# A change to a kernel

A Trainium2 kernel in Tile for eight cores. Each change is traced through the code before it is run; then its result is given, and at the end why.

## The inputs

From the reference program:

~~~python
D_MODEL = 2048
BATCH = 1
SEQ = 512
DEPTH = 2
SB_HEADS = 8
SB_HEAD_DIM = 128
SB_WIDTH = SB_HEADS * SB_HEAD_DIM
POOL_WINDOWS = (2, 4, 8, 16)
POOL_GROUPS = len(POOL_WINDOWS)
POOL_WIDTH = D_MODEL - SB_WIDTH
POOL_GROUP_DIM = POOL_WIDTH // POOL_GROUPS
MIX_WIDTH = SB_WIDTH + POOL_WIDTH
EVEN_IN = 4 * SB_WIDTH + 2 * POOL_WIDTH
BLOCK_Q = 128
RWKV_HEAD_DIM = 64
RWKV_HEADS = D_MODEL // RWKV_HEAD_DIM
DECAY_LORA = 96
ICLR_LORA = 96
GN_EPS = 64e-5
L2_EPS = 1e-12
LN_EPS = 1e-5
DEEPNORM_ALPHA = (2 * DEPTH) ** 0.25
DEEPNORM_BETA = (8 * DEPTH) ** -0.25
N_EVEN = (DEPTH + 1) // 2
N_ODD = DEPTH // 2
kernel_name = "hybrid_stickbreak_pool_rwkv7"
_drawn_inputs = setup_float32
def setup_float32(seed: int = 0) -> dict:
    key = jax.random.key(0)
    ks = list(jax.random.split(key, 32))
    f32 = jnp.float32
    def nrm(i, shape, scale):
        return scale * jax.random.normal(ks[i], shape, f32)
    def unif(i, shape, lo, hi):
        return jax.random.uniform(ks[i], shape, f32, lo, hi)
    D = D_MODEL
    H, N = RWKV_HEADS, RWKV_HEAD_DIM
    return {
        'x': nrm(0, (BATCH, SEQ, D), 1.0),
        'ev_w_in': nrm(1, (N_EVEN, D, EVEN_IN), D ** -0.5),
        'ev_w_pool': nrm(2, (N_EVEN, POOL_GROUPS, POOL_GROUP_DIM, POOL_GROUP_DIM), POOL_GROUP_DIM ** -0.5),
        'ev_pool_scale': 1.0 + nrm(3, (N_EVEN, POOL_WIDTH), 0.1),
        'ev_w_out': nrm(4, (N_EVEN, MIX_WIDTH, D), DEEPNORM_BETA * MIX_WIDTH ** -0.5),
        'od_mu': unif(5, (N_ODD, 6, D), 0.0, 1.0),
        'od_w_r': nrm(6, (N_ODD, D, D), D ** -0.5),
        'od_w_k': nrm(7, (N_ODD, D, D), D ** -0.5),
        'od_w_v': nrm(8, (N_ODD, D, D), D ** -0.5),
        'od_w_g': nrm(9, (N_ODD, D, D), D ** -0.5),
        'od_w0': unif(10, (N_ODD, D), -6.0, 1.0),
        'od_w1': nrm(11, (N_ODD, D, DECAY_LORA), D ** -0.5),
        'od_w2': nrm(12, (N_ODD, DECAY_LORA, D), 0.5 * DECAY_LORA ** -0.5),
        'od_a0': nrm(13, (N_ODD, D), 0.1),
        'od_a1': nrm(14, (N_ODD, D, ICLR_LORA), D ** -0.5),
        'od_a2': nrm(15, (N_ODD, ICLR_LORA, D), 0.5 * ICLR_LORA ** -0.5),
        'od_k_k': 0.85 + nrm(16, (N_ODD, D), 0.05),
        'od_k_a': 1.0 + nrm(17, (N_ODD, D), 0.05),
        'od_r_k': nrm(18, (N_ODD, H, N), 0.1),
        'od_gn_w': 1.0 + nrm(19, (N_ODD, D), 0.05),
        'od_gn_b': nrm(20, (N_ODD, D), 0.02),
        'od_w_o': nrm(21, (N_ODD, D, D), DEEPNORM_BETA * D ** -0.5),
        'ln_g': 1.0 + nrm(22, (DEPTH, D), 0.02),
        'ln_b': nrm(23, (DEPTH, D), 0.02),
    }
def setup_float32(seed=0):
    import zlib
    import numpy as np
    out = dict(_drawn_inputs(seed))
    spreads = {}
    factors = {'ev_pool_scale': 4.506,
     'od_w1': 8.0,
     'od_w2': 8.0,
     'od_a0': 8.0,
     'od_k_k': 38.881,
     'od_k_a': 6.398,
     'od_gn_w': 7.106,
     'od_gn_b': 26.939}
    for name, (base, spread) in spreads.items():
        noise = np.random.default_rng([zlib.crc32(name.encode()), seed]).standard_normal(out[name].shape)
        drawn = base * np.exp(spread * noise) if base else spread * noise
        out[name] = __import__('jax').numpy.asarray(drawn.astype(out[name].dtype))
    for name, factor in factors.items():
        out[name] = (out[name] * factor).astype(out[name].dtype)
    return out
def setup_inputs():
    return {k: jnp.asarray(v).astype(jnp.bfloat16) for k, v in setup_float32(0).items()}
~~~

## The kernel

This version passes the check below. Parts that the changes do not touch are left out, as marked.

~~~python
import math
from collections import deque
from contextlib import ExitStack
from concourse import mybir
import concourse.bass as bass
BF = mybir.dt.bfloat16
F32 = mybir.dt.float32
I32 = mybir.dt.int32
I16 = mybir.dt.int16
ACT = mybir.ActivationFunctionType
ALU = mybir.AluOpType
RG = [list(range(8))]
ALPHA = 4.0 ** 0.25
LN_EPS = 1e-5
GN_EPS = 64e-5
C0 = math.exp(-0.5) / 2.0
ds = bass.ds
CORES = ("core_a", "core_b", "hbm")
def input_shard_spec():
    spec = {
        "ev_w_pool": (None, ("core_a", "core_b"), None, "hbm"),
        "ev_pool_scale": (None, CORES),
        "ev_w_out": (None, None, CORES),
        "od_mu": (None, None, CORES),
        "od_w1": (None, CORES, None),
        "od_a1": (None, CORES, None),
        "od_w2": (None, None, CORES),
        "od_a2": (None, None, CORES),
        "od_r_k": (None, CORES, None),
        "ln_g": (None, CORES),
        "ln_b": (None, CORES),
    }
    for n in ("od_w_r", "od_w_k", "od_w_v", "od_w_g", "od_w_o"):
        spec[n] = (None, None, CORES)
    for n in ("od_w0", "od_a0", "od_k_k", "od_k_a", "od_gn_w", "od_gn_b"):
        spec[n] = (None, CORES)
    return spec
def bc(ap, n):
    p, f = ap.shape
    return ap.unsqueeze(1).to_broadcast([p, n, f])
def kernel(tc, ins, outs):
    nc = tc.nc
    pid = nc.partition_id()
    V, S, G, T = nc.vector, nc.scalar, nc.gpsimd, nc.tensor
    with ExitStack() as es:
        cst = es.enter_context(tc.sbuf_pool(name="cst", bufs=1))
        ps = es.enter_context(tc.psum_pool(name="ps", bufs=1))
        def pt(dtype=F32, tag="ps", bufs=4):
            return ps.tile([128, 512] if dtype == F32 else [128, 1024], dtype, tag=tag, bufs=bufs, name="pst")
        def pj():
            return pt(F32, "pj", 4)
        def ag(o, i, stream):
            with tc.collective(replica_groups=RG, shared_outs=[o], sems=1, stream=stream) as cc:
                (r,) = cc.sems
                n = cc.remote_dma_broadcast_einops(o, i, remote_sem=r, repeat="R p f -> S p R f")
                cc.wait_inc(r, n, acquire=[o])
        def a2a(o, i, stream):
            with tc.collective(replica_groups=RG, shared_outs=[o], sems=1, stream=stream) as cc:
                (r,) = cc.sems
                n = cc.remote_dma_broadcast_einops(o, i, remote_sem=r, rearrange="R p S f -> S p R f")
                cc.wait_inc(r, n, acquire=[o])
        l0 = tc.sbuf_pool(name="l0", bufs=1)
        p0 = l0.__enter__()
        cnt = p0.tile([128, 16], F32, name="cnt")
        G.iota(cnt[:], pattern=[[1, 16]], base=1, channel_multiplier=0, allow_small_or_imprecise_dtypes=True)
        x = ins["x"][0]
        xr = cst.tile([128, 4, 2048], BF, tag="b0", name="xr")
        xview = x.rearrange("(a p) d -> p a d", p=128)
        win = ins["ev_w_in"][0].rearrange("(k p) n -> p k n", p=128)
        w4 = cst.tile([128, 4, 16, 128], BF, tag="b1", name="w4")
        wq, wk, wv, wga = [w4[:, i] for i in range(4)]
        wu = p0.tile([128, 16, 256], BF, name="wu")
        wgb = p0.tile([128, 16, 128], BF, name="wgb")
        grp = pid // 2
        def ldx(j):
            nc.sync.dma_start(out=xr[:, :, 512 * j:512 * j + 512], in_=xview[:, :, 512 * j:512 * j + 512])
        ldx(0)
        ldx(1)
        nc.sync.dma_start(out=wq, in_=win[:, :, ds(pid * 128, 128)])
        ldx(2)
        nc.sync.dma_start(out=wk, in_=win[:, :, ds(pid * 128 + 1024, 128)])
        ldx(3)
        nc.sync.dma_start(out=wv, in_=win[:, :, ds(pid * 128 + 2048, 128)])
        nc.sync.dma_start(out=wu[:], in_=win[:, :, ds(grp * 256 + 4096, 256)])
        nc.sync.dma_start(out=wga, in_=win[:, :, ds(pid * 128 + 3072, 128)])
        nc.sync.dma_start(out=wgb[:], in_=win[:, :, ds(pid * 128 + 5120, 128)])
        prow = cst.tile([32, 128], BF, name="prow")
        V.memset(prow[:], 0.0)
        rows = {}
        nrow = [0]
        def prm(name, src, n):
            rows[name] = nrow[0]
            nc.sync.dma_start(out=prow[nrow[0]:nrow[0] + n, :], in_=src)
            nrow[0] += n
        prm("mu", ins["od_mu"][0].rearrange("m (a f) -> (m a) f", a=2), 12)
        for nm in ["od_w0", "od_a0", "od_k_k", "od_k_a", "od_gn_w", "od_gn_b"]:
            prm(nm, ins[nm][:, :].rearrange("o (a f) -> (o a) f", a=2), 2)
        prm("od_r_k", ins["od_r_k"][0].flatten().rearrange("(a f) -> a f", a=2), 2)
        prm("g0", ins["ln_g"][0:1].rearrange("o (a f) -> (o a) f", a=2), 2)
        prm("b0", ins["ln_b"][0:1].rearrange("o (a f) -> (o a) f", a=2), 2)
        prm("ps", ins["ev_pool_scale"][0:1, :], 1)
        wpool = p0.tile([128, 2, 128], BF, name="wpool")
        nc.sync.dma_start(out=wpool[:], in_=ins["ev_w_pool"][0][0].rearrange("(i p) d -> p i d", p=128))
        gb = cst.tile([128, 2, 2, 256], BF, name="gb")
        for i, nm in enumerate(["ln_g", "ln_b"]):
            nc.sync.dma_start(out=gb[:, i, :, :], in_=ins[nm][:, :].unsqueeze(0).to_broadcast([128, 2, 256]))
        ident = cst.tile([128, 128], BF, name="ident")
        onesb = cst.tile([128, 128], BF, name="onesb")
        nones = cst.tile([128, 128], BF, name="nones")
        ntri = cst.tile([128, 128], BF, name="ntri")
        V.memset(onesb[:], 1.0)
        V.memset(nones[:], -1.0)
        G.affine_select(out=ident[:], in_=onesb[:], pattern=[[-1, 128]], compare_op=ALU.is_equal, fill=0.0, base=0, channel_multiplier=1)
        G.affine_select(out=ntri[:], in_=nones[:], pattern=[[-1, 128]], compare_op=ALU.is_ge, fill=0.0, base=0, channel_multiplier=1)
        xo = cst.tile([128, 4, 256], BF, name="xo")
        nc.sync.dma_start(out=xo[:], in_=xview[:, :, ds(pid * 256, 256)])
        wout = cst.tile([128, 16, 256], BF, tag="wo", name="wout")
        nc.sync.dma_start(out=wout[:], in_=ins["ev_w_out"][0].rearrange("(k p) n -> p k n", p=128))
        w1 = cst.tile([128, 2, 2, 96], BF, name="w1")
        nc.sync.dma_start(out=w1[:, 0, :, :], in_=ins["od_w1"][0].rearrange("(a p) n -> p a n", p=128))
        nc.sync.dma_start(out=w1[:, 1, :, :], in_=ins["od_a1"][0].rearrange("(a p) n -> p a n", p=128))
        w2 = cst.tile([96, 2, 256], BF, name="w2")
        nc.sync.dma_start(out=w2[:, 0, :], in_=ins["od_w2"][0])
        nc.sync.dma_start(out=w2[:, 1, :], in_=ins["od_a2"][0])
        wl = {}
        def ldw(eng, nm, tag=None):
            wl[nm] = cst.tile([128, 16, 256], BF, tag=tag or "t_" + nm, name="t_" + nm)
            eng.dma_start(out=wl[nm][:], in_=ins[nm][0].rearrange("(k p) n -> p k n", p=128))
        ldw(nc.sync, "od_w_k")
        tab = p0.tile([128, 8, 4], F32, name="tab")
        V.memset(tab[:], 0.0)
# ... lines 132 to 135 left out
        gsel = p0.tile([128, 4], F32, name="gsel")
# ... lines 137 to 140 left out
        xT = cst.tile([128, 16, 512], BF, tag="b2", name="xT")
        def trx(kt):
            pq = pt(BF)
            for a in range(4):
                T.transpose(pq[:, 128 * a:128 * a + 128], xr[:, a, 128 * kt:128 * kt + 128], ident[:])
            if kt % 2 == 0:
                V.tensor_copy(xT[:, kt, :], pq[:, 0:512])
            else:
                S.copy(xT[:, kt, :], pq[:, 0:512])
        oq = pj()
        ok = pj()
        def qk(o, w, r):
            for kt in r:
                T.matmul(o[:], w[:, kt, :], xT[:, kt, :], start=(kt == 0), stop=(kt == 15))
# ... lines 155 to 164 left out
        qT = p0.tile([128, 512], BF, name="qT")
        S.activation(qT[:], oq[:], ACT.Copy, scale=128.0 ** -0.5)
        qk(ok, wk, range(12, 16))
        kT = p0.tile([128, 512], BF, name="kT")
        V.tensor_copy(kT[:], ok[:])
        def proj(w, c0=0):
            o = pj()
            for kt in range(16):
                T.matmul(o[:], w[:, kt, c0:c0 + 128], xT[:, kt, :], start=(kt == 0), stop=(kt == 15))
            return o
        vv = p0.tile([128, 4, 128], BF, name="vv")
        vt0 = p0.tile([128, 512], BF, name="vt0")
# ... lines 177 to 183 left out
        sp = p0.tile([128, 4, 512], BF, name="sp")
# ... lines 185 to 192 left out
        pooled = p0.tile([128, 2, 512], BF, name="pooled")
        def pool_group(i):
            uo = proj(wu, 128 * i)
            u = p0.tile([128, 512], F32, name="u")
            acc = p0.tile([128, 512], F32, name="accA")
            acc2 = p0.tile([128, 512], F32, name="accB")
# ... lines 199 to 211 left out
        wt = p0.tile([128, 4, 512], BF, name="wt")
# ... lines 213 to 222 left out
        mo = p0.tile([128, 2, 512], BF, name="mo")
        th = p0.tile([128, 512], F32, name="th")
        sg = p0.tile([128, 2, 512], F32, name="sg")
# ... lines 226 to 232 left out
        mixT = [p0.tile([128, 8, 512], BF, name="mixT%d" % i) for i in range(2)]
# ... lines 234 to 236 left out
        par = cst.tile([128, 32], F32, name="par")
        V.tensor_copy(par[:], pp[:, 0:32])
        def pc(name, j=0):
            r = rows[name] + j
            return par[:, r:r + 1]
        def mu(m, j):
            return pc("mu", 2 * m + j)
        der = cst.tile([128, 32], F32, name="der")
        nder = [0]
        def derive(name, n, *args):
            k = nder[0]
            nder[0] += n
            r = rows[name]
            V.tensor_scalar(der[:, k:k + n], par[:, r:r + n], *args)
            return [der[:, k + i:k + i + 1] for i in range(n)]
        (psh,) = derive("ps", 1, 0.5, None, ALU.mult)
        gbp = proj(wgb)
        mx = pj()
        for i in range(2):
            T.matmul(mx[:], wpool[:, i, :], pooled[:, i, :], start=(i == 0), stop=(i == 1))
        th2 = p0.tile([128, 512], F32, name="th2")
        S.activation(th2[:], gbp[:], ACT.Tanh, scale=0.5)
        V.scalar_tensor_tensor(sg[:, 1, :], th2[:], 1.0, gbp[:], ALU.add, ALU.mult)
        V.scalar_tensor_tensor(mo[:, 1, :], mx[:], psh, sg[:, 1, :], ALU.mult, ALU.mult)
        with tc.manual_schedule(engines={mybir.EngineType.Pool}):
            ag(mixT[1][:], mo[:, 1, :], "b")
            ldw(G, "od_w_v")
            ldw(G, "od_w_r")
        w0h = derive("od_w0", 2, 0.5, None, ALU.mult)
        a0h = derive("od_a0", 2, 0.5, None, ALU.mult)
        kah = derive("od_k_a", 2, 0.5, None, ALU.mult)
        kac = derive("od_k_a", 2, -0.5, 1.0, ALU.mult, ALU.add)
        nkk = derive("od_k_k", 2, -0.5, None, ALU.mult)
        gwh = derive("od_gn_w", 2, 0.5, None, ALU.mult)
        gbh = derive("od_gn_b", 2, 0.5, None, ALU.mult)
        gneps = cst.tile([128, 1], F32, name="gneps")
        G.memset(gneps[:], GN_EPS)
        w1m = cst.tile([128, 2, 2, 96], BF, name="w1m")
        w1s = cst.tile([128, 2, 2, 96], BF, name="w1s")
        for i, m in enumerate([1, 4]):
            for j in range(2):
                V.tensor_scalar(w1m[:, i, j, :], w1[:, i, j, :], mu(m, j), None, ALU.mult)
                V.tensor_tensor(w1s[:, i, j, :], w1[:, i, j, :], w1m[:, i, j, :], ALU.subtract)
        bones = cst.tile([128, 128], BF, name="bones")
        boneh = cst.tile([128, 128], BF, name="boneh")
        bonem = cst.tile([128, 128], BF, name="bonem")
        cmat = cst.tile([128, 128], BF, name="cmat")
        for t, v in ((bones, 1.0), (boneh, 0.5), (bonem, 1.0 / 64)):
            G.memset(t[:], 0.0)
            G.memset(t[0:64, 0:64], v)
            G.memset(t[64:128, 64:128], v)
        V.tensor_tensor(cmat[:], ident[:], bonem[:], ALU.subtract)
        ones32 = cst.tile([128, 128], F32, name="ones32")
        G.memset(ones32[:], 1.0)
        ip = cst.tile([128, 32], I32, name="ip")
        jf = cst.tile([128, 32], I32, name="jf")
        G.iota(ip[:], pattern=[[0, 32]], base=0, channel_multiplier=1)
        G.iota(jf[:], pattern=[[1, 32]], base=0, channel_multiplier=0)
        V.tensor_scalar(ip[:], ip[:], 31, None, ALU.bitwise_and)
        gtl = cst.tile([128, 2, 32], F32, name="gtl")
# ... lines 297 to 299 left out
        yy = cst.tile([128, 2, 32], F32, name="yy")
        for i in range(2):
            V.tensor_tensor(yy[:, i, :], ip[:], gtl[:, i, :], ALU.mult)
        Ip = cst.tile([128, 32], BF, name="Ip")
        V.tensor_scalar(Ip[:], ip[:], 0, None, ALU.is_equal)
        mstr = cst.tile([128, 32], I16, name="mstr")
        V.tensor_scalar(mstr[:], yy[:, 1, :], 1.0, None, ALU.is_ge)
        ge = cst.tile([128, 6, 32], F32, name="ge")
        lvlL = cst.tile([128, 5, 32], I16, name="lvlL")
        for k in range(6):
            V.tensor_scalar(ge[:, k, :], yy[:, 0, :], float(2 ** k), None, ALU.is_ge)
        V.tensor_tensor(lvlL[:], ge[:, 0:5, :], ge[:, 1:6, :], ALU.subtract)
        lvU0 = cst.tile([128, 32], I16, name="lvU0")
        V.tensor_scalar(ge[:, 0, :], yy[:, 1, :], 2.0, None, ALU.is_ge)
        V.tensor_tensor(lvU0[:], mstr[:], ge[:, 0, :], ALU.subtract)
        NTb = [cst.tile([128, 8, 128], BF, name="NTb%d" % j) for j in range(2)]
        mstrb = cst.tile([128, 32], BF, name="mstrb")
        V.tensor_copy(mstrb[:], mstr[:])
        NTp = [cst.tile([128, 8, 32], BF, name="NTp%d" % j) for j in range(2)]
        Tp = [cst.tile([128, 8, 32], BF, name="Tp%d" % j) for j in range(2)]
        TTp = [cst.tile([128, 8, 32], BF, name="TTp%d" % j) for j in range(2)]
        T11 = [cst.tile([64, 8, 64], BF, name="T11%d" % j) for j in range(2)]
        TT = [cst.tile([128, 8, 128], BF, name="TT%d" % j) for j in range(2)]
# ... lines 323 to 327 left out
        def warm(n, rhs):
            o = pj()
            for i in range(n):
                T.matmul(o[:, 0:rhs.shape[1]], ident[:], rhs, start=True, stop=True)
        def out_proj_ln(pool, nm, phases, w, resid, stream):
            yp = [pt() for _ in range(4)]
            nph = len(phases)
            for ph, kts in enumerate(phases):
                last = ph == nph - 1
                def mm(a, i, f, k):
                    T.matmul(yp[a][:, 0:256], f(a), w[:, k, :], start=(ph == 0 and i == 0), stop=(last and i == len(kts) - 1))
                if last:
                    for a in range(4):
                        for i, (f, k) in enumerate(kts):
                            mm(a, i, f, k)
                else:
                    for i, (f, k) in enumerate(kts):
                        for a in range(4):
                            mm(a, i, f, k)
            s = pool.tile([128, 4, 256], F32, tag="lp", name=nm + "s")
            st = pool.tile([128, 8], F32, name=nm + "st")
            junk = pool.tile([128, 256], BF, name=nm + "junk")
            for a in range(4):
                V.scalar_tensor_tensor(s[:, a, :], resid[:, a, :], ALPHA, yp[a][:, 0:256], ALU.mult, ALU.add, accum_out=st[:, a:a + 1])
                S.activation(junk[:], s[:, a, :], ACT.Square, accum_out=st[:, 4 + a:5 + a])
            sta = pool.tile([128, 8, 8], F32, name=nm + "sta")
            ag(sta[:], st[:], stream)
            tot = pool.tile([128, 8], F32, name=nm + "tot")
            V.tensor_reduce(tot[:], sta[:].rearrange("p r f -> p f r"), mybir.AxisListType.X, ALU.add)
            V.tensor_scalar(tot[:], tot[:], 1.0 / 2048, None, ALU.mult)
            m2 = pool.tile([128, 4], F32, name=nm + "m2")
            V.tensor_tensor(m2[:], tot[:, 0:4], tot[:, 0:4], ALU.mult)
            V.scalar_tensor_tensor(m2[:], tot[:, 4:8], LN_EPS, m2[:], ALU.add, ALU.subtract)
            rs = pool.tile([128, 4], F32, name=nm + "rs")
            S.activation(rs[:], m2[:], ACT.Abs_reciprocal_sqrt)
            return s, tot, rs, junk
        phases = [[((lambda a, r=r, i=i: mixT[i][:, r, 128 * a:128 * a + 128]), 8 * i + r) for r in range(8)] for i in range(2)]
        s0, tot0, rs0, junk0 = out_proj_ln(p0, "y0", phases, wout, xo, "c")
        warm(24, junk0[:])
        xn = cst.tile([128, 4, 256], BF, name="xn")
        pq2 = [pt(BF) for _ in range(2)]
        for a in range(4):
            V.tensor_scalar(xn[:, a, :], s0[:, a, :], tot0[:, a:a + 1], rs0[:, a:a + 1], ALU.subtract, ALU.mult)
            for j in range(2):
                T.transpose(pq2[j][:, 128 * a:128 * a + 128], xn[:, a, 128 * j:128 * j + 128], ident[:])
        xc = cst.tile([128, 2, 512], BF, name="xc")
        xx = cst.tile([128, 2, 512], BF, name="xx")
        for j in range(2):
            if j == 0:
                S.activation(xc[:, j, :], pq2[j][:, 0:512], ACT.Identity, scale=pc("g0", j), bias=pc("b0", j))
            else:
                V.tensor_scalar(xc[:, j, :], pq2[j][:, 0:512], pc("g0", j), pc("b0", j), ALU.mult, ALU.add)
            V.tensor_tensor(xx[:, j, 1:512], xc[:, j, 0:511], xc[:, j, 1:512], ALU.subtract)
            V.tensor_scalar(xx[:, j, 0:1], xc[:, j, 0:1], -1.0, None, ALU.mult)
        l0.__exit__(None, None, None)
        p1 = es.enter_context(tc.sbuf_pool(name="l1", bufs=1))
        lp = p1.tile([128, 8, 2, 64], F32, tag="lp", name="lp")
        G.memset(lp[96:128, :, :, :], 0.0)
        for i in range(2):
            h = pt()
            for j in range(2):
                T.matmul(h[0:96, :], w1s[:, i, j, :], xc[:, j, :], start=(j == 0), stop=False, skip_group_check=True)
                T.matmul(h[0:96, 1:512], w1m[:, i, j, :], xc[:, j, 0:511], start=False, stop=(j == 1), skip_group_check=True)
            S.copy(lp[0:96, :, i, :], h[0:96, :].rearrange("p (s t) -> p s t", s=8))
        lr = cst.tile([128, 8, 128], F32, tag="lr", name="lr")
        gath = {}
        mks = {}
        def mix(nm, m):
            mk = p1.tile([128, 2, 512], BF, tag="mk", bufs=4, name="mk_" + nm)
            for j in range(2):
                V.tensor_scalar(mk[:, j, :], xx[:, j, :], mu(m, j), None, ALU.mult)
                V.tensor_tensor(mk[:, j, :], mk[:, j, :], xc[:, j, :], ALU.add)
            mks[nm] = mk
        def ag2(o, i, stream):
            with tc.collective(replica_groups=RG, shared_outs=[o], sems=2, stream=stream) as cc:
                n = [cc.remote_dma_broadcast_einops(o[:, j], i[:, j, :], remote_sem=cc.sems[j], repeat="R p f -> S p R f") for j in range(2)]
                for j in range(2):
                    cc.wait_inc(cc.sems[j], n[j], acquire=[o[:, j]])
        def mix_ag(nm, stream, tag):
            gath[nm] = cst.tile([128, 2, 8, 512], BF, tag=tag, name="g_" + nm)
            ag2(gath[nm][:], mks[nm][:], stream)
        ls = p1.tile([128, 128], F32, name="ls")
        lh = p1.tile([128, 128], BF, name="lh")
        lha = cst.tile([128, 8, 128], BF, name="lha")
        pool_order = tc.manual_schedule(engines={mybir.EngineType.Pool})
        pool_order.__enter__()
        mix("k", 2)
        gath["k"] = cst.tile([128, 2, 8, 512], BF, tag="b0", name="g_k")
        ag(gath["k"][:, 0], mks["k"][:, 0, :], "e0")
        a2a(lr[:], lp[:].rearrange("p s i t -> p s (i t)"), "d")
        ag(gath["k"][:, 1], mks["k"][:, 1, :], "e1")
        V.tensor_reduce(ls[:], lr[:].rearrange("p r f -> p f r"), mybir.AxisListType.X, ALU.add)
        S.activation(lh[:, 0:64], ls[:, 0:64], ACT.Tanh)
        V.tensor_copy(lh[:, 64:128], ls[:, 64:128])
        ag(lha[:], lh[:], "d")
        mix("v", 3)
        mix_ag("v", "f", "b1")
        mix("r", 0)
        mix_ag("r", "g", "b2")
        mix("g", 5)
        x1r = cst.tile([128, 4, 256], F32, name="x1r")
        def lora(i, j):
            h = pt()
            T.matmul(h[:], w2[:, i, 128 * j:128 * j + 128], lha[0:96, :, 64 * i:64 * i + 64], start=True, stop=True)
            return h
        def f2(nm, dt=F32, tag=None):
            return p1.tile([128, 2, 512], dt, tag=tag or nm, name=nm)
        def c4(ap):
            return ap.rearrange("p (c t) -> p c t", c=4)
        cs = p1.tile([128, 2, 4, 129], F32, name="cs")
        ep = p1.tile([128, 2, 4, 129], F32, name="ep")
# ... lines 439 to 443 left out
        dg = p1.tile([128, 2, 3, 128], BF, name="dg")
        def projT(nm, j, o, r):
            w = wl["od_w_" + nm]
            g = gath[nm]
            for i in r:
                T.matmul(o[:], w[:, 2 * (i % 8) + i // 8, 128 * j:128 * j + 128], g[:, i // 8, i % 8, :], start=(i == 0), stop=(i == 15))
        kp = [pj(), pj()]
        kq2 = [p1.tile([128, 512], BF, tag="kq2%d" % j, name="kq2%d" % j) for j in range(2)]
        rn = [p1.tile([128, 512], F32, name="rn%d" % j) for j in range(2)]
        un = [p1.tile([128, 512], F32, name="un%d" % j) for j in range(2)]
        def sumsq(j):
            ss = pt()
            T.matmul(ss[:], bones[:], kq2[j][:], start=True, stop=True)
            S.activation(rn[j][:], ss[:], ACT.Abs_reciprocal_sqrt)
        def kprep(j):
            V.scalar_tensor_tensor(un[j][:], rn[j][:], 1e12, kp[j][:], ALU.min, ALU.mult)
            V.scalar_tensor_tensor(BT[:, j, :], un[j][:], nkk[j], tham[:, j, :], ALU.mult, ALU.mult)
            return V.scalar_tensor_tensor(c4(KQ[:, j, :]), c4(un[j][:]), pc("od_k_k", j), ep[:, j, :, 0:128], ALU.mult, ALU.mult)
# ... lines 462 to 472 left out
        for j in range(2):
            tw[j] = p1.tile([128, 512], F32, tag="rn%d" % j, name="tw")
            S.activation(tw[j][:], hw[j][:], ACT.Tanh, scale=0.5, bias=w0h[j])
            S.activation(tha[:, j, :], ha[j][:], ACT.Tanh, scale=0.5, bias=a0h[j])
        for j in range(2):
            for c in range(4):
                V.tensor_tensor_scan(cs[:, j, c, 1:129], ones32[:], tw[j][:, 128 * c:128 * c + 128], 0.0, ALU.add, ALU.add)
            S.activation(c4(em[:, j, :]), cs[:, j, :, 1:129], ACT.Exp, scale=C0)
            S.activation(ep[:, j, :, :], cs[:, j, :, :], ACT.Exp, scale=-C0)
        for j in range(2):
            V.scalar_tensor_tensor(tham[:, j, :], tha[:, j, :], 1.0, em[:, j, :], ALU.add, ALU.mult)
            if j == 1:
                projT("k", j, kp[j], range(8, 16))
                S.activation(kq2[j][:], kp[j][:], ACT.Square, scale=pc("od_k_k", j))
        for j in range(2):
            sumsq(j)
            last = kprep(j)
        for j in range(2):
            km = p1.tile([128, 512], F32, tag="km", bufs=1, name="km")
            V.tensor_scalar(km[:], tha[:, j, :], kah[j], kac[j], ALU.mult, ALU.add)
            V.tensor_tensor(kme[:, j, :], km[:], em[:, j, :], ALU.mult)
            V.tensor_tensor(K2[:, j, :], kp[j][:], kme[:, j, :], ALU.mult)
        for j in range(2):
            for c in range(3):
                G.tensor_scalar(dg[:, j, c, :], ident[:], ep[:, j, c, 128:129], 1.0, ALU.mult, ALU.mult)
        ldw(G, "od_w_g")
        mix_ag("g", "h", "b0")
        ldw(G, "od_w_o", "wo")
        G.tensor_tensor(x1r[:], xn[:], bc(gb[:, 0, 0, :], 4), ALU.mult)
        G.tensor_tensor(x1r[:], x1r[:], bc(gb[:, 1, 0, :], 4), ALU.add)
        Vt = p1.tile([128, 4, 256], BF, name="Vt")
        Z = cst.tile([128, 4, 4, 128], BF, tag="lr", name="Z")
        WY = p1.tile([128, 4, 4, 128], BF, tag="lp", name="WY")
        BPt = p1.tile([128, 3, 256], BF, name="BPt")
        KPt = p1.tile([128, 3, 256], BF, name="KPt")
        vT = f2("vT", BF)
        AkT = p1.tile([128, 4, 4, 128], BF, tag="em", name="AkT")
        RbT = p1.tile([128, 4, 4, 128], BF, tag="tha", name="RbT")
        RkT = p1.tile([128, 4, 4, 129], BF, tag="cs", name="RkT")
        def vproj(j):
            o = pj()
            for i in range(4):
                projT("v", j, o, range(4 * i, 4 * i + 4))
                if i == 3:
                    S.copy(vT[:, j, :], o[:])
                yield 1.0
        def vtrans(j):
            pq = pt(BF)
            for c in range(4):
                T.transpose(pq[:, 128 * c:128 * c + 128], vT[:, j, 128 * c:128 * c + 128], ident[:])
            V.tensor_copy(Vt[:, :, 128 * j:128 * j + 128], pq[:, 0:512].rearrange("p (c d) -> p c d", c=4))
            yield 0.3
        def kqtrans(j):
            pq = pt(BF)
            for c in range(4):
                T.transpose(pq[:, 128 * c:128 * c + 128], KQ[:, j, 128 * c:128 * c + 128], ident[:])
            S.copy(Z[:, 2 * j:2 * j + 2, :, 0:64], pq[:, 0:512].rearrange("p (c q d) -> p q c d", c=4, q=2))
            yield 0.3
        def decayed(j):
            for src, dst in ((BT, BPt), (K2, KPt)):
                o = pt()
                for c in range(3):
                    T.matmul(o[:, 128 * c:128 * c + 128], src[:, j, 128 * c:128 * c + 128], dg[:, j, c, :], start=True, stop=True)
                (S.copy if dst is BPt else V.tensor_copy)(dst[:, :, 128 * j:128 * j + 128], o[:, 0:384].rearrange("p (c d) -> p c d", c=3))
                yield 0.4
# ... lines 538 to 550 left out
        def akv(j):
            o = pt()
            for q in range(2):
                for c in range(4):
                    T.matmul(o[:, 256 * q + 64 * c:256 * q + 64 * c + 64], AkT[:, 2 * j + q, c, :], Vt[:, c, 64 * (2 * j + q):64 * (2 * j + q) + 64], start=True, stop=True)
            V.tensor_copy(Z[:, 2 * j:2 * j + 2, :, 64:128], o[:].rearrange("p (q c d) -> p q c d", q=2, c=4))
            yield 0.6
        def rproj(j):
            o = pj()
            for i in range(4):
                projT("r", j, o, range(4 * i, 4 * i + 4))
                if i == 3:
                    V.tensor_tensor(c4(RT[:, j, :]), c4(o[:]), ep[:, j, :, 1:129], ALU.mult)
                yield 1.0
        sgl = f2("sgl", F32, "tham")
        def gproj(j):
            o = pj()
            for i in range(4):
                projT("g", j, o, range(4 * i, 4 * i + 4))
                if i == 3:
                    tg = p1.tile([128, 512], F32, tag="rn%d" % j, name="tg")
                    S.activation(tg[:], o[:], ACT.Tanh, scale=0.5)
                    V.scalar_tensor_tensor(sgl[:, j, :], tg[:], 1.0, o[:], ALU.add, ALU.mult)
                yield 1.0
        gB = f2("gB", F32, "kme")
        def bonus(j):
            rk = p1.tile([128, 512], BF, name="rk")
            V.scalar_tensor_tensor(rk[:], RT[:, j, :], pc("od_r_k", j), K2[:, j, :], ALU.mult, ALU.mult)
            o = pt()
            T.matmul(o[:], boneh[:], rk[:], start=True, stop=True)
            V.tensor_tensor(gB[:, j, :], o[:], vT[:, j, :], ALU.mult)
            yield 0.3
        def inverse(j):
            NT, Nb, Tj, TTj, Tf, t11 = NTp[j], NTb[j], Tp[j], TTp[j], TT[j], T11[j]
            NTf = p1.tile([128, 8, 128], BF, name="NTf%d" % j)
            X1 = p1.tile([128, 8, 32], BF, name="X1%d" % j)
            X6 = p1.tile([128, 8, 64], BF, name="X6%d" % j)
            sl4 = [slice(32 * b, 32 * b + 32) for b in range(4)]
            def p32(t):
                return t[:, 0:256].rearrange("p (u d) -> p u d", u=8)
            def diag():
                for s in sl4[0:2]:
                    V.tensor_copy(Tf[s, :, s], TTj[s, :, :])
                for s in sl4[2:4]:
                    S.copy(Tf[s, :, s], TTj[s, :, :])
# ... lines 596 to 665 left out
        Mt = p1.tile([128, 2, 2, 64], BF, name="Mt")
        Sst = p1.tile([128, 2, 4, 64], BF, name="Sst")
        QT = p1.tile([128, 2, 4, 128], BF, name="QT")
        oT = [p1.tile([128, 512], BF, tag="kq2%d" % j, name="oT%d" % j) for j in range(2)]
        mo1 = p1.tile([128, 2, 512], BF, tag="mk", bufs=4, name="mo1")
        oO, oN = [None, None], [None, None]
        def hsl(h):
            return slice(64 * h, 64 * h + 64)
        def tz(j):
            for q in range(2):
                o = pt()
                for c in range(4):
                    T.matmul(o[:, 128 * c:128 * c + 128], TT[j][:, 4 * q + c, :], Z[:, 2 * j + q, c, :], start=True, stop=True)
                if q == 0:
                    S.copy(WY[:, :, 2 * j + q, :], c4(o[:]))
                else:
                    V.tensor_copy(WY[:, :, 2 * j + q, :], c4(o[:]))
                yield 0.5
        def trans(j):
            o = pt()
            for c in (1, 2):
                for q in range(2):
                    h = 2 * j + q
                    oo = o[64 * q:64 * q + 64, 64 * c:64 * c + 64]
                    T.matmul(oo, WY[:, c, h, 0:64], BPt[:, c, hsl(h)], start=True, stop=False)
                    T.matmul(oo, ident[64 * q:64 * q + 64, 64 * q:64 * q + 64], dg[64 * q:64 * q + 64, j, c, 64 * q:64 * q + 64], start=False, stop=True)
            V.tensor_copy(Mt[:, j, :, :], o[:, 64:192].rearrange("p (c d) -> p c d", c=2))
            o = pt()
            oN[j] = o
            for c in range(3):
                for q in range(2):
                    h = 2 * j + q
                    oo = o[64 * q:64 * q + 64, 64 * c:64 * c + 64]
                    T.matmul(oo, KPt[:, c, hsl(h)], Vt[:, c, hsl(h)], start=(c == 0), stop=False, skip_group_check=True)
                    T.matmul(oo, BPt[:, c, hsl(h)], WY[:, c, h, 64:128], start=False, stop=(c == 0), skip_group_check=True)
            V.tensor_copy(Sst[:, j, 1, :], o[:, 0:64])
            yield 0.9
        def qtm(j):
            o = pt()
            for c in range(1, 4):
                for q in range(2):
                    h = 2 * j + q
                    T.matmul(o[64 * q:64 * q + 64, 128 * c:128 * c + 128], WY[:, c, h, 0:64], RbT[:, h, c, :], start=True, stop=True)
            V.tensor_tensor(QT[:, j, 1:4, :], o[:, 128:512].rearrange("p (c t) -> p c t", c=3), RT[:, j, 128:512].rearrange("p (c t) -> p c t", c=3), ALU.add)
            yield 0.6
        def chain(j, c):
            o = oN[j]
            for q in range(2):
                s = slice(64 * q, 64 * q + 64)
                T.matmul(o[s, 64 * c:64 * c + 64], Mt[s, j, c - 1, :], Sst[s, j, c, :], start=False, stop=True, skip_group_check=True)
            V.tensor_copy(Sst[:, j, c + 1, :], o[:, 64 * c:64 * c + 64])
            yield 0.2
        def omain(j):
            o = pj()
            oO[j] = o
            for c in range(4):
                sl = slice(128 * c, 128 * c + 128)
                for q in range(2):
                    h = 2 * j + q
                    oo = o[64 * q:64 * q + 64, sl]
                    T.matmul(oo, Vt[:, c, hsl(h)], RkT[:, h, c, 0:128], start=(c == 0), stop=False, skip_group_check=True)
                for q in range(2):
                    h = 2 * j + q
                    oo = o[64 * q:64 * q + 64, sl]
                    T.matmul(oo, WY[:, c, h, 64:128], RbT[:, h, c, :], start=False, stop=(c == 0), skip_group_check=True)
                if c % 2:
                    yield 1.0
        def ostate(j):
            o = oO[j]
            for c in range(1, 4):
                for q in range(2):
                    s = slice(64 * q, 64 * q + 64)
                    T.matmul(o[s, 128 * c:128 * c + 128], Sst[s, j, c, :], QT[s, j, c, :], start=False, stop=True, skip_group_check=True)
            yield 0.6
        og = [cst.tile([128, 8, 512], BF, tag="t_od_w_" + "kv"[j], name="og%d" % j) for j in range(2)]
        def gn(j):
            S.copy(oT[j][:], oO[j][:])
            V.scalar_tensor_tensor(gB[:, j, :], gB[:, j, :], gbh[j], sgl[:, j, :], ALU.add, ALU.mult)
            yield
            oc = pj()
            T.matmul(oc[:], cmat[:], oT[j][:], start=True, stop=True)
            o2 = p1.tile([128, 512], BF, tag="kq2%d" % j, name="o2")
            S.activation(o2[:], oc[:], ACT.Square)
            av = p1.tile([128, 512], F32, tag="un%d" % j, name="av")
            V.scalar_tensor_tensor(av[:], oc[:], gwh[j], sgl[:, j, :], ALU.mult, ALU.mult)
            yield
            vr = pj()
            T.matmul(vr[:], bonem[:], o2[:], start=True, stop=True)
            rr = p1.tile([128, 512], F32, tag="rn%d" % j, name="rr")
            S.activation(rr[:], vr[:], ACT.Abs_reciprocal_sqrt, bias=gneps[:, 0:1])
            V.tensor_tensor(av[:], av[:], rr[:], ALU.mult)
            V.tensor_tensor(mo1[:, j, :], av[:], gB[:, j, :], ALU.add)
            ag(og[j][:], mo1[:, j, :], "i%d" % j)
            yield
        def steps(g, n=1000):
            for _ in range(n):
                try:
                    next(g)
                except StopIteration:
                    return
        def pump(t):
            while t > 0.1 and fill:
                try:
                    t -= next(fill[0]) or 0.3
                except StopIteration:
                    fill.popleft()
        def part(g, n):
            for _ in range(n):
                yield next(g)
        fill = deque()
        i0, i1 = inverse(0), inverse(1)
        v0, v1, g0, g1 = vproj(0), vproj(1), gproj(0), gproj(1)
        steps(v0, 2)
        steps(v1, 2)
        steps(i0, 1)
        steps(v0)
        steps(i1, 1)
        steps(v1)
        steps(kqtrans(0))
        steps(vtrans(0))
        steps(i0, 1)
        steps(i1, 1)
        fill.extend([score(AkT, K2, KQ, 0, ALU.is_gt), vtrans(1), decayed(0), rproj(0), akv(0),
                     score(RbT, BT, RT, 0, ALU.is_ge), score(RkT, K2, RT, 0, ALU.is_ge), bonus(0),
                     kqtrans(1), score(AkT, K2, KQ, 1, ALU.is_gt), decayed(1), rproj(1), akv(1),
# ... lines 791 to 794 left out
            for g in list(live):
                try:
                    next(g)
                    pump(0.9)
                except StopIteration:
                    live.remove(g)
        o0, o1, n0, n1 = omain(0), omain(1), gn(0), gn(1)
        steps(tz(0))
        pump(1000)
        fill.extend([part(g0, 1), trans(0), part(g0, 1), tz(1), chain(0, 1), qtm(0), trans(1), part(o0, 1), chain(0, 2), part(g0, 1), chain(1, 1),
                     part(o0, 1), part(g0, 1), ostate(0), qtm(1), chain(1, 2), part(g1, 1), part(n0, 1), part(g1, 1), part(o1, 1), part(n0, 1), part(o1, 1),
                     part(g1, 2), part(n0, 1), ostate(1), n1])
        pump(1000)
        pe_order.__exit__(None, None, None)
        pool_order.__exit__(None, None, None)
        phases = [[((lambda a, r=r, j=j: og[j][:, r, 128 * a:128 * a + 128]), 2 * r + j) for r in range(8)] for j in range(2)]
        s1, tot1, rs1, junk1 = out_proj_ln(p1, "y1", phases, wl["od_w_o"], x1r, "c")
        fo = p1.tile([128, 4, 256], BF, tag="KQ", name="fo")
        fa = cst.tile([128, 4, 8, 256], BF, tag="b2", name="fa")
        for a in range(4):
            V.scalar_tensor_tensor(s1[:, a, :], s1[:, a, :], tot1[:, a:a + 1], gb[:, 0, 1, :], ALU.subtract, ALU.mult)
            V.scalar_tensor_tensor(fo[:, a, :], s1[:, a, :], rs1[:, a:a + 1], gb[:, 1, 1, :], ALU.mult, ALU.add)
        with tc.collective(replica_groups=RG, shared_outs=[fa[:]], sems=4, stream="k") as cc:
            n = [cc.remote_dma_broadcast_einops(fa[:, a], fo[:, a, :], remote_sem=cc.sems[a], repeat="R p f -> S p R f") for a in range(4)]
            for a in range(4):
                cc.wait_inc(cc.sems[a], n[a], acquire=[fa[:, a]])
        for a in range(4):
            nc.sync.dma_start(out=outs[0][0][128 * a:128 * a + 128, :].rearrange("p (r f) -> p r f", r=8), in_=fa[:, a])
~~~

## The check

Each version is built for the chip and then run in the instruction-level simulator with its race detector on. The run must end, and the outputs must be finite and agree with the reference within bounds. A version can fail by a data race, a semaphore race, a deadlock, NaN or inf, wrong values, a read of memory that it has not written, or a refusal by the build. The simulator fills memory that was never written with NaN and refuses most reads of bytes that still belong to an earlier tile. Tile gives a tile its slot at its first write; tiles of one tag take their slots in the order in which the code first writes them, while other ready work may be reordered; a deadlock over slots is found when the kernel is built. The race detector takes semaphore waits and drains, with what follows from them, as order. Queue order serves between TensorE's matmuls and transposes, except in the row-tile case below; on another engine it does not order a compute instruction's write after an earlier compute instruction's read, whatever the distance. It also counts as data races, when nothing orders them, two engines on one PSUM bank and 32-partition quadrant, reads included; two matmuls from different row tiles of one tiling mode into one bank and quadrant; and two Pool instructions in which different Q7 cores both read or both write the same 16 partitions, the cores being counted from each operand's start partition. A wait on an engine's compute instruction covers its earlier compute instructions. Most reads of SBUF or PSUM bytes last written under another tensor's name are refused, padding included.

## Change 1, to the kernel above

~~~diff
--- before.py
+++ after.py
@@ -3,6 +3,7 @@
 from contextlib import ExitStack
 from concourse import mybir
 import concourse.bass as bass
+from concourse.libnrt import PhysicalAddress, get_dma_mask_from_physical, logical_to_physical_core_id
 BF = mybir.dt.bfloat16
 F32 = mybir.dt.float32
 I32 = mybir.dt.int32
@@ -27,10 +28,8 @@
         "od_w2": (None, None, CORES),
         "od_a2": (None, None, CORES),
         "od_r_k": (None, CORES, None),
-        "ln_g": (None, CORES),
-        "ln_b": (None, CORES),
     }
-    for n in ("od_w_r", "od_w_k", "od_w_v", "od_w_g", "od_w_o"):
+    for n in ("od_w_r", "od_w_k", "od_w_v", "od_w_g"):
         spec[n] = (None, None, CORES)
     for n in ("od_w0", "od_a0", "od_k_k", "od_k_a", "od_gn_w", "od_gn_b"):
         spec[n] = (None, CORES)
@@ -96,14 +95,11 @@
         for nm in ["od_w0", "od_a0", "od_k_k", "od_k_a", "od_gn_w", "od_gn_b"]:
             prm(nm, ins[nm][:, :].rearrange("o (a f) -> (o a) f", a=2), 2)
         prm("od_r_k", ins["od_r_k"][0].flatten().rearrange("(a f) -> a f", a=2), 2)
-        prm("g0", ins["ln_g"][0:1].rearrange("o (a f) -> (o a) f", a=2), 2)
-        prm("b0", ins["ln_b"][0:1].rearrange("o (a f) -> (o a) f", a=2), 2)
+        prm("g0", ins["ln_g"][0:1, ds(pid * 256, 256)].rearrange("o (a f) -> (o a) f", a=2), 2)
+        prm("b0", ins["ln_b"][0:1, ds(pid * 256, 256)].rearrange("o (a f) -> (o a) f", a=2), 2)
         prm("ps", ins["ev_pool_scale"][0:1, :], 1)
         wpool = p0.tile([128, 2, 128], BF, name="wpool")
         nc.sync.dma_start(out=wpool[:], in_=ins["ev_w_pool"][0][0].rearrange("(i p) d -> p i d", p=128))
-        gb = cst.tile([128, 2, 2, 256], BF, name="gb")
-        for i, nm in enumerate(["ln_g", "ln_b"]):
-            nc.sync.dma_start(out=gb[:, i, :, :], in_=ins[nm][:, :].unsqueeze(0).to_broadcast([128, 2, 256]))
         ident = cst.tile([128, 128], BF, name="ident")
         onesb = cst.tile([128, 128], BF, name="onesb")
         nones = cst.tile([128, 128], BF, name="nones")
@@ -267,6 +263,8 @@
         kah = derive("od_k_a", 2, 0.5, None, ALU.mult)
         kac = derive("od_k_a", 2, -0.5, 1.0, ALU.mult, ALU.add)
         nkk = derive("od_k_k", 2, -0.5, None, ALU.mult)
+        g0a = derive("g0", 2, ALPHA, None, ALU.mult)
+        b0a = derive("b0", 2, ALPHA, None, ALU.mult)
         gwh = derive("od_gn_w", 2, 0.5, None, ALU.mult)
         gbh = derive("od_gn_b", 2, 0.5, None, ALU.mult)
         gneps = cst.tile([128, 1], F32, name="gneps")
@@ -286,6 +284,10 @@
             G.memset(t[0:64, 0:64], v)
             G.memset(t[64:128, 64:128], v)
         V.tensor_tensor(cmat[:], ident[:], bonem[:], ALU.subtract)
+        pairm = cst.tile([128, 128], F32, name="pairm")
+        for h in range(2):
+            for h2 in range(2):
+                V.tensor_scalar(pairm[64 * h:64 * h + 64, 64 * h2:64 * h2 + 64], ident[64 * h:64 * h + 64, 64 * h:64 * h + 64], 0.5, None, ALU.mult)
         ones32 = cst.tile([128, 128], F32, name="ones32")
         G.memset(ones32[:], 1.0)
         ip = cst.tile([128, 32], I32, name="ip")
@@ -389,6 +391,10 @@
                 T.matmul(h[0:96, :], w1s[:, i, j, :], xc[:, j, :], start=(j == 0), stop=False, skip_group_check=True)
                 T.matmul(h[0:96, 1:512], w1m[:, i, j, :], xc[:, j, 0:511], start=False, stop=(j == 1), skip_group_check=True)
             S.copy(lp[0:96, :, i, :], h[0:96, :].rearrange("p (s t) -> p s t", s=8))
+        xca = cst.tile([128, 8, 2, 64], BF, name="xca")
+        xcr = cst.tile([128, 8, 2, 64], BF, name="xcr")
+        for j in range(2):
+            S.activation(xca[:, :, j, :], pq2[j][:, 0:512].rearrange("p (s t) -> p s t", s=8), ACT.Identity, scale=g0a[j], bias=b0a[j])
         lr = cst.tile([128, 8, 128], F32, tag="lr", name="lr")
         gath = {}
         mks = {}
@@ -409,7 +415,7 @@
         ls = p1.tile([128, 128], F32, name="ls")
         lh = p1.tile([128, 128], BF, name="lh")
         lha = cst.tile([128, 8, 128], BF, name="lha")
-        pool_order = tc.manual_schedule(engines={mybir.EngineType.Pool})
+        pool_order = tc.manual_schedule(engines={mybir.EngineType.Pool, mybir.EngineType.SP})
         pool_order.__enter__()
         mix("k", 2)
         gath["k"] = cst.tile([128, 2, 8, 512], BF, tag="b0", name="g_k")
@@ -424,8 +430,8 @@
         mix_ag("v", "f", "b1")
         mix("r", 0)
         mix_ag("r", "g", "b2")
+        a2a(xcr[:].rearrange("p r j t -> p r (j t)"), xca[:].rearrange("p s j t -> p s (j t)"), "d")
         mix("g", 5)
-        x1r = cst.tile([128, 4, 256], F32, name="x1r")
         def lora(i, j):
             h = pt()
             T.matmul(h[:], w2[:, i, 128 * j:128 * j + 128], lha[0:96, :, 64 * i:64 * i + 64], start=True, stop=True)
@@ -497,9 +503,13 @@
                 G.tensor_scalar(dg[:, j, c, :], ident[:], ep[:, j, c, 128:129], 1.0, ALU.mult, ALU.mult)
         ldw(G, "od_w_g")
         mix_ag("g", "h", "b0")
-        ldw(G, "od_w_o", "wo")
-        G.tensor_tensor(x1r[:], xn[:], bc(gb[:, 0, 0, :], 4), ALU.mult)
-        G.tensor_tensor(x1r[:], x1r[:], bc(gb[:, 1, 0, :], 4), ALU.add)
+        wof = [None] * 16
+        wov = ins["od_w_o"][0].rearrange("(k p) n -> p k n", p=128)
+        def ldwo(tag, k0, n):
+            t = cst.tile([128, n, 2048], BF, tag=tag, name="wof%d" % k0)
+            nc.sync.dma_start(out=t[:], in_=wov[:, k0:k0 + n, :])
+            for i in range(n):
+                wof[k0 + i] = t[:, i, :]
         Vt = p1.tile([128, 4, 256], BF, name="Vt")
         Z = cst.tile([128, 4, 4, 128], BF, tag="lr", name="Z")
         WY = p1.tile([128, 4, 4, 128], BF, tag="lp", name="WY")
@@ -737,7 +747,7 @@
                     s = slice(64 * q, 64 * q + 64)
                     T.matmul(o[s, 128 * c:128 * c + 128], Sst[s, j, c, :], QT[s, j, c, :], start=False, stop=True, skip_group_check=True)
             yield 0.6
-        og = [cst.tile([128, 8, 512], BF, tag="t_od_w_" + "kv"[j], name="og%d" % j) for j in range(2)]
+        og = [cst.tile([128, 8, 64], BF, name="og%d" % j) for j in range(2)]
         def gn(j):
             S.copy(oT[j][:], oO[j][:])
             V.scalar_tensor_tensor(gB[:, j, :], gB[:, j, :], gbh[j], sgl[:, j, :], ALU.add, ALU.mult)
@@ -755,7 +765,7 @@
             S.activation(rr[:], vr[:], ACT.Abs_reciprocal_sqrt, bias=gneps[:, 0:1])
             V.tensor_tensor(av[:], av[:], rr[:], ALU.mult)
             V.tensor_tensor(mo1[:, j, :], av[:], gB[:, j, :], ALU.add)
-            ag(og[j][:], mo1[:, j, :], "i%d" % j)
+            a2a(og[j][:], mo1[:, j, :].rearrange("p (s t) -> p s t", s=8), "i%d" % j)
             yield
         def steps(g, n=1000):
             for _ in range(n):
@@ -781,6 +791,10 @@
         steps(v0)
         steps(i1, 1)
         steps(v1)
+        ldwo("b1", 0, 4)
+        ldwo("t_od_w_v", 4, 2)
+        ldwo("wo", 6, 2)
+        ldwo("t_od_w_k", 8, 2)
         steps(kqtrans(0))
         steps(vtrans(0))
         steps(i0, 1)
@@ -798,25 +812,79 @@
                     pump(0.9)
                 except StopIteration:
                     live.remove(g)
+        y = [None, None]
+        def resid():
+            for b in range(2):
+                y[b] = pt()
+            for k in range(16):
+                h, b = divmod(k // 4, 2)
+                T.matmul(y[b][64 * h:64 * h + 64, 128 * (k % 4):128 * (k % 4) + 128], xcr[:, k // 2, k % 2, :], ident[:], start=(k % 4 == 0), stop=False, skip_group_check=True)
+            yield 1.0
         o0, o1, n0, n1 = omain(0), omain(1), gn(0), gn(1)
+        ldwo("b2", 10, 4)
+        ldwo("t_od_w_r", 14, 2)
         steps(tz(0))
         pump(1000)
         fill.extend([part(g0, 1), trans(0), part(g0, 1), tz(1), chain(0, 1), qtm(0), trans(1), part(o0, 1), chain(0, 2), part(g0, 1), chain(1, 1),
                      part(o0, 1), part(g0, 1), ostate(0), qtm(1), chain(1, 2), part(g1, 1), part(n0, 1), part(g1, 1), part(o1, 1), part(n0, 1), part(o1, 1),
-                     part(g1, 2), part(n0, 1), ostate(1), n1])
+                     part(g1, 2), part(n0, 1), ostate(1), part(n1, 1), resid(), n1])
         pump(1000)
+        gb2 = cst.tile([128, 2, 1024], BF, tag="t_od_w_g", name="gb2")
+        for i, nm in enumerate(["ln_g", "ln_b"]):
+            for h in range(2):
+                nc.sync.dma_start(out=gb2[64 * h:64 * h + 64, i, :], in_=ins[nm][1:2, 1024 * h:1024 * h + 1024].to_broadcast([64, 1024]))
+        def omm(r, j, b):
+            for h in range(2):
+                T.matmul(y[b][64 * h:64 * h + 64, :], og[j][:, r, :], wof[2 * r + j][:, 1024 * h + 512 * b:1024 * h + 512 * b + 512],
+                         start=False, stop=(j == 1 and r == 7), skip_group_check=True)
+        for r in range(8):
+            for b in range(2):
+                omm(r, 0, b)
+        for b in range(2):
+            for r in range(8):
+                omm(r, 1, b)
+        bst = p1.tile([128, 2, 6], F32, name="bst")
+        for b in range(2):
+            V.bn_stats(bst[:, b, :], y[b][:])
+        mv = p1.tile([128, 2], F32, name="mv")
+        V.bn_aggr(mv[:], bst[:])
+        V.scalar_tensor_tensor(mv[:, 1:2], mv[:, 0:1], mv[:, 0:1], mv[:, 1:2], ALU.mult, ALU.add)
+        tp = pt()
+        T.matmul(tp[:, 0:2], pairm[:], mv[:], start=True, stop=True)
+        tot1 = p1.tile([128, 2], F32, name="tot1")
+        V.tensor_copy(tot1[:], tp[:, 0:2])
+        m21 = p1.tile([128, 1], F32, name="m21")
+        V.tensor_tensor(m21[:], tot1[:, 0:1], tot1[:, 0:1], ALU.mult)
+        V.scalar_tensor_tensor(m21[:], tot1[:, 1:2], LN_EPS, m21[:], ALU.add, ALU.subtract)
+        rs1 = p1.tile([128, 1], F32, name="rs1")
+        S.activation(rs1[:], m21[:], ACT.Abs_reciprocal_sqrt)
         pe_order.__exit__(None, None, None)
         pool_order.__exit__(None, None, None)
-        phases = [[((lambda a, r=r, j=j: og[j][:, r, 128 * a:128 * a + 128]), 2 * r + j) for r in range(8)] for j in range(2)]
-        s1, tot1, rs1, junk1 = out_proj_ln(p1, "y1", phases, wl["od_w_o"], x1r, "c")
         fo = p1.tile([128, 4, 256], BF, tag="KQ", name="fo")
-        fa = cst.tile([128, 4, 8, 256], BF, tag="b2", name="fa")
-        for a in range(4):
-            V.scalar_tensor_tensor(s1[:, a, :], s1[:, a, :], tot1[:, a:a + 1], gb[:, 0, 1, :], ALU.subtract, ALU.mult)
-            V.scalar_tensor_tensor(fo[:, a, :], s1[:, a, :], rs1[:, a:a + 1], gb[:, 1, 1, :], ALU.mult, ALU.add)
+        fa = cst.tile([128, 8, 4, 256], BF, tag="b0", name="fa")
+        for q in range(4):
+            cols = slice(256 * q, 256 * q + 256)
+            t1 = p1.tile([128, 256], F32, tag="un%d" % (q % 2), name="t1")
+            V.scalar_tensor_tensor(t1[:], y[q // 2][:, 256 * (q % 2):256 * (q % 2) + 256], tot1[:, 0:1], gb2[:, 0, cols], ALU.subtract, ALU.mult)
+            V.scalar_tensor_tensor(fo[:, q, :], t1[:], rs1[:, 0:1], gb2[:, 1, cols], ALU.mult, ALU.add)
         with tc.collective(replica_groups=RG, shared_outs=[fa[:]], sems=4, stream="k") as cc:
-            n = [cc.remote_dma_broadcast_einops(fa[:, a], fo[:, a, :], remote_sem=cc.sems[a], repeat="R p f -> S p R f") for a in range(4)]
-            for a in range(4):
-                cc.wait_inc(cc.sems[a], n[a], acquire=[fa[:, a]])
-        for a in range(4):
-            nc.sync.dma_start(out=outs[0][0][128 * a:128 * a + 128, :].rearrange("p (r f) -> p r f", r=8), in_=fa[:, a])
+            for arm in tc.SwitchCoreId([mybir.EngineType.Pool]):
+                rank = arm.logical % 8
+                first = arm.logical - rank
+                phys = [logical_to_physical_core_id(first + r, arm.node_id_4) for r in range(8)]
+                if rank:
+                    pa = PhysicalAddress.from_phys(phys[0], node_id=arm.node_id_4)
+                    for q in range(4):
+                        cc.remote_dma(fa[:, rank, q, :], fo[:, q, :], remote_sem=cc.sems[q], pid=pa.pnc, routing_id=pa.rid,
+                                      dma_engine_mask=get_dma_mask_from_physical(phys[rank], phys[0]))
+                else:
+                    cc.wait_entry_barrier(synchronizes=[fa[:]])
+                    inc = sum(bin(get_dma_mask_from_physical(phys[r], phys[0])).count("1") for r in range(1, 8))
+                    for q in range(4):
+                        cc.wait_inc(cc.sems[q], inc, acquire=[fa[:, :, q, :]])
+        out = outs[0][0]
+        nc.sync.dma_start(out=out[0:64, :].rearrange("p (h c) -> h p c", h=2), in_=fo[:].rearrange("p q c -> p (q c)"))
+        for q in range(4):
+            for h in range(2):
+                o = out[64:512, 1024 * h + 256 * q:1024 * h + 256 * q + 256].rearrange("(r p) c -> p r c", r=7)
+                (nc.sync if h else nc.scalar).dma_start(out=o, in_=fa[64 * h:64 * h + 64, 1:8, q, :])
~~~

### Trace

1. Hunks, in order.
   - The import adds physical-address helpers. The spec drops `ln_g`, `ln_b` and `od_w_o`, so each core sees them whole.
   - `prm("g0")` and `prm("b0")` slice by `pid`; `gb` goes.
   - `g0a` and `b0a` are derived; `pairm` [128,128] F32 is built.
   - `xca` and `xcr` are added; ScalarE reads `pq2` again.
   - SP joins the manual order. An `a2a` of `xca` is added on stream "d"; `x1r` goes.
   - `ldwo` loads whole rows of `od_w_o` into tags b1, t_od_w_v, wo, t_od_w_k, b2, t_od_w_r.
   - `og` shrinks to [128,8,64] and is filled by `a2a`.
   - `resid`, `gb2` (tag t_od_w_g), `omm`, batch statistics and `tp` replace `out_proj_ln`.
   - `fa` becomes [128,8,4,256], tag b0, filled by per-core arms; the output DMAs change.

2. Parameter counts. `prow` holds mu 12, six pairs 12, r_k 2, g0 2, b0 2, ps 1, which is 31 of 32 rows. `der` holds 1+2·9=19 of 32 columns. `ln_g[0:1, ds(pid*256,256)]` split in two gives features 256·pid+128j+p, as the shard did. No `gb` or `x1r` reader is left among the printed lines.

3. Does `pq2` survive to the `xca` activation? Tag "ps" has four banks: `pq2` takes two and the two `h` tiles the other two. `xca` reads `pq2[j]` after those, and later `pt()` tiles must wait for that reader. The values are ALPHA·g0·xn+ALPHA·b0, the old residual. Closed.

4. Does the exchange index correctly? Destination S receives block s=S of every R, so `xcr[p,R,j,t]` is feature 256R+128j+p for token 64S+t. In `resid`, `xcr[:, k//2, k%2, :]` is feature block k.
   - k=0: h=0, b=0, columns 0:128, start.
   - k=7: h=0, b=1, columns 384:512, no start.
   - k=8: h=1, b=0, partitions 64:128, start.
   - k=15: h=1, b=1, columns 384:512.
   Global column 1024h+512b+128(k%4)=128k agrees. `start` clears the bank only on the quadrants written (the Trainium skill, PSUM page), so h=1 starting does not disturb h=0.

5. The projection uses `og[j][:, r, :]` with `wof[2r+j]`, rows 256r+128j+p, and columns 1024h+512b. Loads cover k=0–3, 4–5, 6–7, 8–9, 10–13, 14–15, all sixteen. Slot bytes: four rows of 2048 bf16 are 16 KiB, equal to b1 and b2; two rows are 8 KiB, equal to [128,16,256]. Nothing overflows.

6. Can SP deadlock at `ldwo("b2", 10, 4)`? It is traced before `pump(1000)`, so some `rproj` reads of `gath["r"]` may still come later in the text. SP then stalls until those reads finish. They run on TensorE and need `gath["r"]` and `od_w_r`, loaded by Pool; nothing in them waits on SP. The first SP-dependent TensorE work is `omm`, after every fill entry. The earlier loads wait only on v and k projections and `wout`. `gb2` follows on SP after the g projections. No cycle shows; the left-out lines 791 to 794 hold the rest of the fill list and the loop head.

7. PSUM hold: `y[0]` and `y[1]` keep two "ps" banks from `resid` on. Afterwards `n1` uses "pj" only, and `tp` takes a third "ps" bank. `oN` has had its last reads by then. No slot cycle.

8. Statistics: `bn_stats` reads 512 fp32 from one bank per b, and `bn_aggr` yields mean and variance over 1024 columns. mean·mean+var is the second moment. `pairm[p,m]` is 0.5 where p%64 equals m%64, so `tp` averages the two halves of a token on both partition halves. LayerNorm then follows the old formula. `pairm` and `mv` are both F32. `gb2` rows 64h take columns 1024h, matching `y`.

9. Space: `gb` (2 KiB) and `x1r` (4 KiB) leave; `pairm`, `xca`, `xcr` and two `og` tiles add about 6.5 KiB, while the `y1` helper tiles go. Growth is small.

10. Final gather on core 0: ranks 1 to 7 send `fo[:, q, :]` to `fa[:, rank, q, :]`, and core 0 waits on `sems[q]` for the sum of the seven masks' bits. Each participating engine posts +1, so this count means all data landed. `fa[:, 1:8]` is written; slot r=0 is never read, since `1:8` is taken. `out[64:512]` with r=7 puts rank r at row 64r. Core 0 is correct.

11. And cores 1 to 7? Their arm contains only `cc.remote_dma(fa[:, rank, q, :], fo[:, q, :], ... pid=pa.pnc ...)`, a write into core 0's memory. No printed line writes their own `fa`. Yet `dma_start(out=o, in_=fa[64 * h:64 * h + 64, 1:8, q, :])` stands outside the `for arm` loop, so every core runs it. On those cores the b0 slot last held `g_g`, written as `gath["g"]` by `mix_ag("g", "h", "b0")`. For h=0, q=0 on core 3 the read covers partitions 0:64, r=1..7, columns 0:256: bytes last written under the name of another tensor. The old broadcast filled `fa` on all eight cores. The check refuses such a read.

12. The `out[0:64]` store pairs a [2,64,1024] view with a [128,1024] one; element order agrees (h, t, c). Whether unequal ranks are accepted the Trainium skill does not say, so it remains a smaller doubt.

13. Weighing: the arithmetic and slot order hold, and core 0's result should be right. The read in step 11 is met on every schedule by seven cores, unless only core 0 is examined. The forecast is a refused read of another tile's bytes in `fa`.

Verdict before the run: it reads memory that it has not written, or goes out of bounds (chance of passing: 40 in 100).

### Result

The version read memory that it had not written, or went out of bounds.

~~~text
concourse.bass_interp.WorkerFailure: Worker process crashed during simulation: 2 (exit code 1), 3 (exit code 1), 4 (exit code 1), 5 (exit code 1), 6 (exit code 1), 7 (exit code 1), 8 (exit code 1)
Worker 2 raised RuntimeError: Attempt to read data for sbuf tensor fa_1972 (id: 174) accessed memory that's potentially conflicting with
- g_g_974 (line 413, id: 125)
(The other workers' errors are in this exception's `raised`, and on stderr.)
~~~

## Trying a fix

Step 11 found it. Worker 2's message names `fa_1972` (id 174) against `g_g_974` (id 125), the b0 pair; workers 2 to 8 match the seven ranks. The unguarded stores need every core's `fa` filled. They also put each core's own `fo` at rows 0:64, right on core 0 alone.

~~~diff
--- before.py
+++ after.py
@@ -862,5 +862,5 @@
         pool_order.__exit__(None, None, None)
         fo = p1.tile([128, 4, 256], BF, tag="KQ", name="fo")
-        fa = cst.tile([128, 8, 4, 256], BF, tag="b0", name="fa")
+        fa = cst.tile([128, 4, 8, 256], BF, tag="b0", name="fa")
         for q in range(4):
             cols = slice(256 * q, 256 * q + 256)
@@ -869,22 +869,10 @@
             V.scalar_tensor_tensor(fo[:, q, :], t1[:], rs1[:, 0:1], gb2[:, 1, cols], ALU.mult, ALU.add)
         with tc.collective(replica_groups=RG, shared_outs=[fa[:]], sems=4, stream="k") as cc:
-            for arm in tc.SwitchCoreId([mybir.EngineType.Pool]):
-                rank = arm.logical % 8
-                first = arm.logical - rank
-                phys = [logical_to_physical_core_id(first + r, arm.node_id_4) for r in range(8)]
-                if rank:
-                    pa = PhysicalAddress.from_phys(phys[0], node_id=arm.node_id_4)
-                    for q in range(4):
-                        cc.remote_dma(fa[:, rank, q, :], fo[:, q, :], remote_sem=cc.sems[q], pid=pa.pnc, routing_id=pa.rid,
-                                      dma_engine_mask=get_dma_mask_from_physical(phys[rank], phys[0]))
-                else:
-                    cc.wait_entry_barrier(synchronizes=[fa[:]])
-                    inc = sum(bin(get_dma_mask_from_physical(phys[r], phys[0])).count("1") for r in range(1, 8))
-                    for q in range(4):
-                        cc.wait_inc(cc.sems[q], inc, acquire=[fa[:, :, q, :]])
+            n = [cc.remote_dma_broadcast_einops(fa[:, q], fo[:, q, :], remote_sem=cc.sems[q], repeat="R p f -> S p R f") for q in range(4)]
+            for q in range(4):
+                cc.wait_inc(cc.sems[q], n[q], acquire=[fa[:, q]])
         out = outs[0][0]
-        nc.sync.dma_start(out=out[0:64, :].rearrange("p (h c) -> h p c", h=2), in_=fo[:].rearrange("p q c -> p (q c)"))
         for q in range(4):
             for h in range(2):
-                o = out[64:512, 1024 * h + 256 * q:1024 * h + 256 * q + 256].rearrange("(r p) c -> p r c", r=7)
-                (nc.sync if h else nc.scalar).dma_start(out=o, in_=fa[64 * h:64 * h + 64, 1:8, q, :])
+                o = out[:, 1024 * h + 256 * q:1024 * h + 256 * q + 256].rearrange("(r p) c -> p r c", r=8)
+                (nc.sync if h else nc.scalar).dma_start(out=o, in_=fa[64 * h:64 * h + 64, q])
~~~

Each of the four broadcasts fills `fa[:, q]` on all eight cores, and each store waits for its own count, so no byte of `g_g` is read. Eight ranks of 64 tokens cover all 512 rows, and `fa` stays at 16 KiB. The token-sharded projection and its local statistics remain. A wrong value or race in that new arithmetic, hidden by the crash, is the remaining risk; nothing printed shows one. Chance of passing: 84 in 100.

The patched version passed the check.

The run confirms that the refused read is gone and that no hidden fault follows it in the simulator; the patched version was not run on a chip. The patch cures the fault: every core's `fa` is filled before it is stored. It gives up the gather to core 0 alone and the direct store of `fo`, while the token-sharded projection and its local statistics stay. The `concourse.libnrt` import is left unused and could go.

## Why change 1 failed

The deciding rule is the check's own: most reads of bytes last written under another tensor's name are refused, the stores' reads of `fa` among them. Before the change, the final broadcast wrote all of `fa` on each of the eight cores, and each store waited through `acquire=[fa[:, a]]`, so the unguarded stores were safe.

On a chip the stale bytes would only be copied into those seven cores' own outputs, while the first core's `fa[:, 1:8]` is written by its peers. The code suggests that only the checker objects there.

The trace in hindsight. The forecast was right, and step 11 decided it.

Step 9's sum stands when recounted: the two `og` tiles take 2 KiB, `xca` and `xcr` 4 KiB and `pairm` 0.5 KiB, 6.5 KiB together.

Step 12's doubt, over a store that pairs a three-dimensional view with a two-dimensional one, did not stop the build: the failing version reached simulation with that store in it. The patched version drops the store, so its pass says nothing about it. Steps 6 and 7 rested partly on left-out lines of the fill list; the build reached simulation, so no slot deadlock was found, and the pass of the patched version bears out the arithmetic of steps 4, 5 and 8.

To carry over. When a broadcast to all cores becomes a send to one, check every read of the destination that still runs on all cores, and what tile last held its slot there.
